# A change to a kernel

A Trainium2 kernel in raw Bass. Each change is traced through the code before it is run; then its result is given, and at the end why.

## The inputs

From the reference program:

~~~python
D_MODEL = 2048
BATCH = 1
SEQ = 256
DEPTH = 2
N_EVEN = (DEPTH + 1) // 2
N_ODD = DEPTH // 2
Q_BLOCK = 128
EPS = 1e-6
NEG_INF = -1e30
NSA_HEADS = 8
NSA_KV_HEADS = 2
NSA_GROUP = NSA_HEADS // NSA_KV_HEADS
NSA_HEAD_DIM = 128
CMP_LEN = 32
CMP_STRIDE = 16
CMP_HIDDEN = 256
SLC_LEN = 64
SLC_TOPN = 16
WINDOW = 512
MLA_HEADS = 8
MLA_Q_RANK = 512
MLA_KV_RANK = 512
MLA_NOPE = 128
MLA_ROPE = 64
MLA_V = 128
ROPE_THETA = 10000.0
FOX_HEADS = 16
FOX_HEAD_DIM = D_MODEL // FOX_HEADS
REL_BUCKETS = 32
REL_MAX_DIST = 4096
FFN_HIDDEN = ((8 * D_MODEL + 2) // 3 + 255) // 256 * 256
EVEN_SPLITS = (NSA_HEADS * NSA_HEAD_DIM, 3 * 2 * NSA_KV_HEADS * NSA_HEAD_DIM, 3 * NSA_HEADS,
               MLA_Q_RANK, MLA_KV_RANK, MLA_ROPE)
EVEN_IN = sum(EVEN_SPLITS)
EVEN_MIX = NSA_HEADS * NSA_HEAD_DIM + MLA_HEADS * MLA_V
FOX_SPLITS = (D_MODEL, D_MODEL, D_MODEL, FOX_HEADS, D_MODEL)
FOX_IN = sum(FOX_SPLITS)
kernel_name = 'hybrid_nsa_mla_fox_trunk'
~~~

The reference program's inputs, by name, type and shape:

~~~text
x: float32 [1, 256, 2048]
c: float32 [1, 2048]
positions: int32 [1, 256]
rel_bias: float32 [32, 8]
ada_w: float32 [2, 2048, 12288]
ada_b: float32 [2, 12288]
norm_mix: float32 [2, 2048]
norm_ffn: float32 [2, 2048]
ffn_w1: float32 [2, 2048, 5632]
ffn_w3: float32 [2, 2048, 5632]
ffn_w2: float32 [2, 5632, 2048]
even_w_in: float32 [1, 2048, 3672]
even_w_out: float32 [1, 2048, 2048]
nsa_gate_b: float32 [1, 24]
nsa_cmp_pos_k: float32 [1, 32, 128]
nsa_cmp_w1_k: float32 [1, 4096, 256]
nsa_cmp_w2_k: float32 [1, 256, 128]
nsa_cmp_pos_v: float32 [1, 32, 128]
nsa_cmp_w1_v: float32 [1, 4096, 256]
nsa_cmp_w2_v: float32 [1, 256, 128]
mla_q_norm: float32 [1, 512]
mla_w_uq: float32 [1, 512, 1536]
mla_kv_norm: float32 [1, 512]
mla_w_ukv: float32 [1, 512, 2048]
fox_w_in: float32 [1, 2048, 8208]
fox_w_out: float32 [1, 2048, 2048]
fox_f_b: float32 [1, 16]
fox_q_norm: float32 [1, 128]
fox_k_norm: float32 [1, 128]
final_norm: float32 [2048]
~~~

## The kernel

This version passes the check below. Parts that the changes do not touch are left out, as marked.

~~~python
from contextlib import ExitStack
import numpy as np
import concourse.bass as bass
import concourse.mybir as mybir
F32, F32R, BF16, I32 = mybir.dt.float32, mybir.dt.float32r, mybir.dt.bfloat16, mybir.dt.int32
ALU, ACT, AX = mybir.AluOpType, mybir.ActivationFunctionType, mybir.AxisListType
P, T, D, FF = 128, 256, 2048, 5632
KT = D // P
EPS, NEG = 1e-6, -1e30
RING = 4
SH1, SC1, G1, SH2, SC2, G2 = range(6)
# ... lines 12 to 18 stand in the diff
ADA_APART = (1, SH1)
ADA_BEFORE = dict(zip([v for v in ADA_DONE if v != ADA_APART][1:], [v for v in ADA_DONE if v != ADA_APART]))
BUCKET_FROM = [1, 2, 3, 4, 5, 6, 7, 8, 9, 10, 11, 12, 13, 14, 15, 16, 23, 32, 46, 64, 91, 128, 182, 256,
               363, 512, 725, 1024, 1449, 2048, 2897]
C_ID, C_UT, C_ONE, C_NEG, C_THR, C_INV, C_CM, C_CN = 0, 128, 256, 384, 512, 513, 545, 575
C_ALL = 605
V_C, V_MIX, V_FFN, V_QN, V_KVN, V_FQ, V_FK, V_PK = 0, 16, 48, 80, 84, 88, 89, 90
V_PV, V_ADA = 122, 154
def constants():
    c = np.zeros((P, C_ALL), np.float32)
    i = np.arange(P)
    c[:, C_ID:C_ID + P] = np.eye(P)
    c[:, C_UT:C_UT + P] = i[:, None] <= i[None, :]
    c[:, C_ONE:C_ONE + P] = 1.0
    c[:, C_NEG:C_NEG + P] = np.where(i[None, :] > i[:, None], NEG, 0.0)
    c[:, C_THR] = np.tile(np.array([NEG] + BUCKET_FROM, np.float32), 4)
    c[:, C_INV:C_INV + 32] = np.float32(10000.0) ** (-np.arange(32, dtype=np.float32) / np.float32(32))
    end = np.arange(N_CMP) * CMP_STRIDE + CMP_LEN - 1
    for tb in range(2):
        seen = end[None, :] <= (i + P * tb)[:, None]
        c[:, C_CM + 15 * tb:C_CM + 15 * tb + 15] = seen
        c[:, C_CN + 15 * tb:C_CN + 15 * tb + 15] = np.where(seen, 0.0, NEG)
    return c
class Unit:
    def __init__(self, kind, s, n, w_before, a_before, r_before, src=None, nk=0, cols=0, kt0=0, vec=None, kt=0):
        self.kind, self.s, self.n, self.w_before, self.a_before, self.r_before = kind, s, n, w_before, a_before, r_before
        self.src, self.nk, self.cols, self.kt0, self.vec, self.kt = src, nk, cols, kt0, vec, kt
        if kind == "a":
            self.vec, self.kt = ADA_ORDER[n]
class Chunk:
    def __init__(self, name, i, units, buf, before):
        self.name, self.i, self.units, self.buf, self.before = name, i, units, buf, before
        self.w = [u for u in units if u.kind == "w"]
# ... lines 52 to 55 left out
    def tick(self, ins, key, by=1):
# ... lines 57 to 64 left out
class Plan:
# ... lines 66 to 69 left out
    def unit(self, kind, **kw):
        u = Unit(kind, self.s, {"w": self.w, "a": self.a, "r": self.r}[kind], self.w, self.a, self.r, **kw)
        self.s += 1
        self.w += kind == "w"
        self.a += kind == "a"
        self.r += kind == "r"
        self.kinds.append(kind)
        return u
    def chunk(self, name, i, weights, ada=0, buf=None, early=()):
        units, done = [], 0
        for j, (src, nk, cols, kt0) in enumerate(weights):
            units.append(early[j] if j < len(early) else self.unit("w", src=src, nk=nk, cols=cols, kt0=kt0))
            while done < ada * (j + 1) // len(weights):
                units.append(self.unit("a"))
# ... lines 84 to 88 left out
class Up:
    def __init__(self, plan, layer, part, first, n, ada):
        self.vec = ADA_ORDER[plan.a][0] if ada else None
        assert not ada or ADA_ORDER[plan.a][1] == 0
        self.layer, self.first, self.n, self.ada = layer, first, n, ada
        self.key = ("up", layer, part)
        self.peel = int(part == 0)
        self.na = 4 if ada else 0
        self.s0, self.w0, self.a0, self.before = plan.s, plan.w, plan.a, list(plan.last)
        self.pattern = []
        for j in range(8):
            self.pattern.append(("w", j))
            if ada and j >= 4:
                self.pattern.append(("a", j - 4))
        assert len(self.pattern) % RING == 0
        assert plan.kinds[-RING:] == ["w"] * RING
        for i in range(n):
            for kind, j in self.pattern:
                u = plan.unit(kind, nk=4, cols=512)
                if i == j == 0 and kind == "w":
                    self.unit0 = u
        plan.last = [self.key + ("gate",), self.key + ("up",)]
    def at(self, kind, j):
        return self.pattern.index((kind, j))
class Machine:
    def __init__(self, nc, t, ctx, known):
# ... lines 115 to 128 left out
        self.RAW = sb("RAW", [P, RING, 2048])
        self.WHI = sb("WHI", [P, 2, 2048], F32R)
        self.WLO = sb("WLO", [P, 2, 2048], F32R)
        ((self.AHI, self.ALO), (_, self.XG), (self.O, self.BF, self.W2C, self.HCT, self.KCT, self.VCN),
         (_, self.KN, self.KRT, self.RP)) = overlay(
            [("AHI", [P, KT, T], F32R), ("ALO", [P, KT, T], F32R)],
            [("XG_ROOM", [P, KT, T], F32), ("XG", [P, KT, T], F32)],
# ... lines 136 to 138 left out
        (self.GHI, self.GLO), (self.XT, self.CQH, self.CQL), (self.QN, self.QR), (self.KT_F, self.V_F) = overlay(
            [("GHI", [P, KT, T], F32R), ("GLO", [P, KT, T], F32R)],
# ... lines 141 to 158 left out
        self.COND = sb("COND", [P, KT])
        self.GS = sb("GS", [P, 4, KT])
        self.SHM = sb("SHM", [P, 4, KT])
        self.MD = sb("MD", [P, KT])
# ... lines 163 to 192 left out
        self.PS = ctx.enter_context(nc.psum_tensor("PS", [P, 8, 512], F32))
        self.ID, self.UT, self.ONE = (self.CON[:, c:c + P] for c in (C_ID, C_UT, C_ONE))
        self.raw_full = [ctx.enter_context(nc.semaphore(f"raw_full{i}")) for i in range(RING)]
        self.make_plan(t)
    def __getitem__(self, name):
        if name not in self.signals:
            self.signals[name] = Signal(self.ctx.enter_context(self.nc.semaphore(name)),
                                        self.known.get(name) if self.known else None)
        return self.signals[name]
    def acc(self, buf):
        return self.PS[:, 2 * buf:2 * buf + 2, :]
    def tps(self, k):
        return self.PS[:, 4 + 2 * k:6 + 2 * k, :].rearrange("p a (b t) -> p (a b) t", t=T)
    def x_turned(self, g):
        return self.PS[:, 2 * (g % 2):2 * (g % 2) + 2, :].rearrange("p a (b t) -> p (a b) t", t=T)
    def scaled_rows(self, g):
        return (self.ST, self.S2)[g % 2][:].rearrange("p a (b t) -> p (a b) t", t=T)
    def rows_key(self, c, tb):
        return c.key if tb else (c.key, 0)
    def adder(self, vec):
        return self.ACC2 if vec == ADA_APART else self.ACC
    def make_plan(self, t):
        plan = self.plan = Plan()
        def rows(w, cols, n, per=4, tiles=KT):
            return [(w[k * P:(k + per) * P, cols:cols + n].rearrange("(k p) n -> p k n", p=P), per, n, k)
                    for k in range(0, tiles, per)]
        win, wout, fin, fout = (t[n][0] for n in ("even_w_in", "even_w_out", "fox_w_in", "fox_w_out"))
        self.prologue, self.opening = [], []
        for kt in range(KT):
            if kt >= KT - 2:
# ... lines 223 to 229 stand in the diff
            (tuple(win[:, a:b].rearrange("(k p) n -> p k n", p=P) for a, b in ((2560, 2584), (3608, 3672))), KT, 88, 0)]))
        self.cmp_in = [[plan.unit("r", src=src, nk=nk, cols=cols, kt0=kt0) for src, nk, cols, kt0 in rows(t[n][0], 0, 256, per=8, tiles=32)]
                       for n in ("nsa_cmp_w1_k", "nsa_cmp_w1_v")]
        self.nsa_ada = [plan.unit("a") for _ in range(8)]
        self.mla_in = ([plan.chunk("mla", i, rows(t["mla_w_uq"][0], 384 * i, 384, tiles=4), 1) for i in range(4)]
                       + [plan.chunk("mla", 4 + i, rows(t["mla_w_ukv"][0], 512 * i, 512, tiles=4), 1) for i in range(4)])
        self.mla_ada = [plan.unit("a") for _ in range(8)]
        self.even_out = [plan.chunk("out0", i, rows(wout, 512 * i, 512), (3, 3, 2, 0)[i]) for i in range(4)]
        def ffn(layer, ada_up, ada_down):
            parts = []
            for k, (first, n) in enumerate(((0, 4), (4, 4), (8, 3))):
                up = Up(plan, layer, k, first, n, ada_up[k])
                down = []
                for i in range(4):
                    ws = [(t["ffn_w2"][layer][512 * (first + c):512 * (first + c + 1), 512 * i:512 * i + 512]
                           .rearrange("(k p) n -> p k n", p=P), 4, 512, 4 * ((c + 1) % n)) for c in range(n)]
                    down.append(plan.chunk(f"down{layer}{k}", i, ws, ada_down[k][i]))
                parts.append((up, down))
            return parts
        none = (0, 0, 0, 0)
        self.ffns = [ffn(0, (True, True, True), ((3, 3, 2, 0), (3, 3, 2, 0), (2, 1, 1, 0)))]
        self.fox_kind = [("q", 0), ("f", 0), ("k", 0), ("v", 0)] + [(kind, part) for part in (1, 2, 3) for kind in "qkv"]
        self.fox_at = {kp: s for s, kp in enumerate(self.fox_kind)}
        self.fox_in = [plan.chunk("fox", s, rows(fin, 3 * D, 16, per=KT) if kind == "f" else rows(fin, D * "qkv".index(kind) + 512 * part, 512), 1)
                       for s, (kind, part) in enumerate(self.fox_kind)]
        self.fox_g = [plan.chunk("fox_g", i, rows(fin, 3 * D + 16 + 512 * i, 512), (3, 2, 3, 2)[i], buf=(i + 1) % 2) for i in range(4)]
        self.fox_out = [plan.chunk("out1", i, rows(fout, 512 * i, 512), (3, 3, 3, 0)[i], buf=(i + 1) % 2) for i in range(4)]
# ... lines 257 to 263 stand in the diff
        self.norm_of = {"out0": 1, "down02": 2, "out1": 3, "down12": "final"}
        order = [("even_in", i) for i in range(7)] + [("cmp", 0), ("cmp", 1)]
        order += [("mla", i) for i in range(6)] + [("rope", i) for i in range(3)] + [("mla", 6), ("mla", 7)] + [("even_o", g) for g in range(4)]
        for layer in range(2):
            order += [("norm", 2 * layer + 1, g) for g in range(4)]
            for k in range(3):
                order += [("up", layer, k), ("up", layer, k, "last")]
            if layer == 0:
                order += [("norm", 2, g) for g in range(4)] + [("fox", s) for s, (kind, _) in enumerate(self.fox_kind) if kind in "qk"]
                order += [("fox_g", i) for i in range(4)]
        self.before_batch = dict(zip(order[1:], order[:-1]))
    def freed_by(self, key):
        name, i = key[0], key[1]
        if name == "even_in":
            return ("st_copied", key) if i < 3 else ("nv_ready", key) if i < 5 else ("st_ready", key) if i < 7 else ("gk_kept", key)
        if name == "up":
            return ("silu_done", key) if key[-1] == "gate" else ("st_ready", key[:3] + ("last",))
        if name == "mla":
            return ("heads_kept", key)
        if name == "fox":
            return ({"q": "st_ready", "k": "st_ready", "v": "heads_kept", "f": "fz_ready"}[self.fox_kind[i][0]], key)
        if name == "fox_g":
            return ("og_ready", key)
        if name == "cmp":
# ... lines 288 to 294 stand in the diff
        if key[0] == "norm":
            return ("tf_ready", key + (None,))
        if key in (("even_in", 5), ("even_in", 6)):
            return ("tf_ready", key)
        if key[0] in ("even_o", "up", "fox_g"):
            return ("lo_split", key)
        return ("t_read", key)
    def w_view(self, tile, u):
        return tile[:, (u.s if tile is self.RAW else u.n) % (RING if tile is self.RAW else 2), 0:u.nk * u.cols]
def flat(tile):
    return tile.rearrange("p a b -> p (a b)")
def sync_program(block, nc, t, out, m):
    @block.sync
    def _(sp):
        kinds = m.plan.kinds
        def load(u):
            if u.s >= RING:
                if kinds[u.s - RING] == "r":
                    sp.wait_ge(m["row_used"].sem, u.r_before - sum(k == "r" for k in kinds[u.s - RING + 1:u.s]))
                elif kinds[u.s - RING] == "w":
                    sp.wait_ge(m["lo_ready"].sem, u.w_before - sum(k == "w" for k in kinds[u.s - RING + 1:u.s]))
                else:
                    sp.wait_ge(m["ada_used"].sem, u.a_before - sum(k == "a" for k in kinds[u.s - RING + 1:u.s]))
            slot, full = u.s % RING, m.raw_full[u.s % RING]
            if u.src is None:
                (layer, seg), kt = u.vec, u.kt
                sp.dma_start(m.RAW[:, slot, :], t["ada_w"][layer][P * kt:P * kt + P, D * seg:D * seg + D]).then_inc(full, 16)
                return
            dst = m.w_view(m.RAW, u).rearrange("p (k n) -> p k n", n=u.cols)
# ... lines 324 to 332 left out
        def load_up(up):
            w1, w3 = t["ffn_w1"][up.layer], t["ffn_w3"][up.layer]
            layer, seg = up.vec or (0, 0)
            def turn(i, first):
                for j, (kind, n) in enumerate(up.pattern):
                    held, k = up.pattern[j - RING]
                    ago = j < RING
                    if first and ago:
                        sp.wait_ge(m["lo_ready"].sem, up.w0 - (RING - 1 - j))
# ... lines 342 to 345 left out
                    slot = (up.s0 + j) % RING
                    if kind == "a":
                        at = slice(P * n, P * n + P) if first else bass.ds(i * (4 * P) + P * n, P)
                        sp.dma_start(m.RAW[:, slot, :], t["ada_w"][layer][at, D * seg:D * seg + D]).then_inc(m.raw_full[slot], 16)
                    else:
                        at = slice(512 * up.first, 512 * up.first + 512) if first else bass.ds(i * 512 + 512 * up.first, 512)
                        src = (w1 if n < 4 else w3)[512 * (n % 4):512 * (n % 4) + 512, at]
                        sp.dma_start(m.RAW[:, slot, :].rearrange("p (k n) -> p k n", n=512),
# ... lines 354 to 358 left out
        for u in m.prologue[:RING]:
# ... lines 360 to 362 left out
        for u in m.prologue[RING:]:
            load(u)
        for c in m.even_in:
            for u in c.units:
                if u not in m.opening:
# ... lines 368 to 395 left out
def gpsimd_program(block, nc, t, out, m):
    @block.gpsimd
    def _(pool):
        m["zeroed"].tick(pool.memset(m.RBS, 0.0), "shifted")
        m["zeroed"].tick(pool.memset(m.TBL, 0.0), "table")
        rows = [t["ada_b"][layer:layer + 1, D * seg:D * seg + D] for layer, seg in ((0, G1), (0, G2), (1, G1), (1, G2))]
# ... lines 402 to 407 left out
        pool.wait_ge(m["ada_sum"].sem, m["ada_sum"].at(((1, G2), 3)))
        m["gain_full"].tick(pool.dma_start(m.ACC[:], t["final_norm"].rearrange("(a n) -> a n", a=1).to_broadcast([P, D])), 0, 16)
        pool.wait_ge(m["gain_full"].sem, m["gain_full"].at(0))
def scalar_program(block, nc, t, out, m):
    @block.scalar
    def _(act):
        A = nc.scalar.activation
        def wait(name, key):
            act.wait_ge(m[name].sem, m[name].at(key))
        prepared = set()
        def hi(u):
# ... lines 419 to 421 left out
            act.wait_ge(m.raw_full[u.s % RING], 16 * (u.s // RING + 1))
            if isinstance(u.src, tuple):
                wait(f"kr_full{u.s % RING}", u.kt0)
            if u.n >= 2:
                act.wait_ge(m["w_used"].sem, u.n - 1)
            A(m.w_view(m.WHI, u), m.w_view(m.RAW, u), ACT.Copy).then_inc(m["hi_ready"].sem, 1)
# ... lines 428 to 470 left out
        def keep_x(n, i):
# ... lines 472 to 476 left out
            for j in range(4):
                kt = 4 * i + j
                src = m.PS[:, 6:8, P * j:P * j + P] if i == 3 else m.tps(i % 2)[:, j, :].rearrange("p (b t) -> p b t", b=2)
                m["xg_kept"].tick(A(m.XG[:, kt, :].rearrange("p (b t) -> p b t", b=2), src, ACT.Copy, scale=m.GS[:, n, kt:kt + 1]), ("norm", n, i))
# ... lines 481 to 487 left out
        def highs(n, g, tb=None):
# ... lines 489 to 492 left out
            for j in range(4):
                kt = 4 * g + j
                m["hi_split"].tick(A(m.AHI[:, kt, cols], m.scaled_rows(g)[:, j, cols], ACT.Identity, bias=m.SHM[:, n, kt:kt + 1]), ("norm", n, g, tb, j))
# ... lines 496 to 508 left out
        for at, src in ((V_C, t["c"].rearrange("a (k p) -> (a k) p", p=P)),
                        (V_MIX, t["norm_mix"].rearrange("a (k p) -> (a k) p", p=P)),
                        (V_FFN, t["norm_ffn"].rearrange("a (k p) -> (a k) p", p=P)),
                        (V_QN, t["mla_q_norm"].rearrange("a (k p) -> (a k) p", p=P)),
                        (V_KVN, t["mla_kv_norm"].rearrange("a (k p) -> (a k) p", p=P)),
                        (V_FQ, t["fox_q_norm"]), (V_FK, t["fox_k_norm"]), (V_PK, t["nsa_cmp_pos_k"][0])):
# ... lines 515 to 519 left out
        m["silu_done"].tick(A(m.COND[:], m.VC[:, V_C:V_C + KT], ACT.Silu), "cond")
# ... lines 521 to 537 left out
        for u in m.opening:
            hi(u)
        wait("gs_ready", 0)
        for kt in range(KT):
            m["hi_split"].tick(A(m.AHI[:, kt, :], m.XG[:, kt, :], ACT.Identity, scale=m.GS[:, 0, kt:kt + 1], bias=m.SHM[:, 0, kt:kt + 1]), ("norm", 0, kt))
# ... lines 543 to 560 left out
        for i in range(2):
            act.wait_ge(m["row_used"].sem, m.cmp_in[i][-1].n + 1)
# ... lines 563 to 614 left out
        def ffn(parts, key, then, come, norm_in):
            for k, (up, down) in enumerate(parts):
# ... lines 617 to 620 left out
                def hi_at(i, j):
                    s = up.at("w", j) if j < 8 else per
                    act.wait_ge(m.raw_full[(up.s0 + s) % RING], i * (16 * per // RING) + 16 * ((up.s0 + s) // RING + 1))
                    act.wait_ge(m["w_used"].sem, i * 8 + (up.w0 + j - 1))
                    A(m.WHI[:, (up.w0 + j) % 2, :], m.RAW[:, (up.s0 + s) % RING, :], ACT.Copy).then_inc(m["hi_ready"].sem, 1)
# ... lines 626 to 671 left out
        def fox_first(c):
# ... lines 673 to 680 left out
            kind, part = m.fox_kind[c.i]
            if kind == "f":
# ... lines 683 to 686 left out
            elif kind == "v":
# ... lines 688 to 719 left out
def tensor_program(block, nc, t, out, m):
    @block.tensor
    def _(pe):
        mm, turn = nc.tensor.matmul, nc.tensor.transpose
        def wait(name, key):
            pe.wait_ge(m[name].sem, m[name].at(key))
        def product(u_n, nk, cols, stat, dst, first, last, rows=(0, 1)):
            whi, wlo = (w[:, u_n % 2, 0:nk * cols].rearrange("p (k n) -> p k n", n=cols) for w in (m.WHI, m.WLO))
            for k in range(nk):
                for tb in rows:
                    xh, xl = stat(k, tb)
                    mm(dst(tb), xh, whi[:, k, :], start=first and k == 0, stop=False)
                    mm(dst(tb), xh, wlo[:, k, :], start=False, stop=False)
                    ins = mm(dst(tb), xl, whi[:, k, :], start=False, stop=last and k == nk - 1)
# ... lines 734 to 739 left out
        def turned_product(u, stat, dst, first, last):
            whi, wlo = (w[:, u.n % 2, 0:u.nk * u.cols].rearrange("p (k n) -> p k n", n=u.cols) for w in (m.WHI, m.WLO))
            for k in range(u.nk):
                xh, xl = stat(k, None)
                mm(dst, whi[:, k, :], xh, start=first and k == 0, stop=False)
                mm(dst, wlo[:, k, :], xh, start=False, stop=False)
                ins = mm(dst, whi[:, k, :], xl, start=False, stop=last and k == u.nk - 1)
            return ins
        def unit(c, j, stat, ready, rows=(0, 1)):
            u = c.w[j]
            if j == 0 and c.before:
                wait(*m.freed_by(c.before))
            if ready:
                wait(*ready)
            pe.wait_ge(m["lo_ready"].sem, u.n + 1)
            if c.key in (("even_in", 7), ("fox", m.fox_at["f", 0])):
                turned_product(u, stat, m.acc(c.buf)[0:u.cols, 0, 0:T], j == 0, j == len(c.w) - 1).then_inc(m["w_used"].sem, 1)
                return
            ins = product(u.n, u.nk, u.cols, stat, lambda tb: m.acc(c.buf)[0:P if len(rows) == 2 else 30, tb, 0:u.cols],
                          j == 0, j == len(c.w) - 1, rows)
            ins.then_inc(m["w_used"].sem, 1)
        def finish(v):
            pe.wait_ge(m["ada_used"].sem, ADA_DONE[v])
            acc = m.adder(v)
            if v[1] in (G1, G2):
                if v == (1, G1):
                    wait("t_read", ("fox", m.fox_at["k", 3]))
                for q in range(4):
                    if q >= 2:
                        wait("row_read", (v, q - 2))
                    m["ada_sum"].tick(mm(m.PS[:, 6 + q % 2, :], m.ONE, acc[:, 512 * q:512 * q + 512], start=True, stop=True), (v, q))
            else:
                bank = m.sum_bank(v)
                for j in range(KT):
                    ins = mm(m.PS[:, bank, j:j + 1], acc[:, P * j:P * j + P], m.ONE[:, 0:1], start=True, stop=True)
                m["ada_sum"].tick(ins, (v, 3))
        def batch(key, blocks, k=0, st=True):
            if st:
                wait(m.staged_by(key), key)
            earlier = m.before_batch.get(key)
# ... lines 780 to 811 left out
        def spread(n, tb):
# ... lines 813 to 815 left out
            m["spread_done"].tick(mm(m.PS[:, 4 + tb, 0:P], m.ONE, m.DG[:, tb, :], start=True, stop=True), (n, tb))
# ... lines 817 to 835 left out
        def first_unit(n, u_n, dst):
            whi, wlo = (w[:, u_n % 2, :].rearrange("p (k n) -> p k n", n=512) for w in (m.WHI, m.WLO))
            for tb in range(2):
                for k in range(4):
                    wait("lo_split", ("norm", n, 0, tb, k))
                    xh, xl = (a[:, k, P * tb:P * tb + P] for a in (m.AHI, m.ALO))
                    mm(dst(tb), xh, whi[:, k, :], start=k == 0, stop=False)
                    mm(dst(tb), xh, wlo[:, k, :], start=False, stop=False)
                    ins = mm(dst(tb), xl, whi[:, k, :], start=False, stop=False)
# ... lines 845 to 847 left out
        def opening_unit(c, j):
# ... lines 849 to 851 left out
            for k in range(4):
                kt = u.kt0 + k
                wait("lo_split", ("norm", 0, kt))
                for tb in range(2):
                    xh, xl = (a[:, kt, P * tb:P * tb + P] for a in (m.AHI, m.ALO))
                    dst = m.acc(c.buf)[:, tb, :]
                    mm(dst, xh, whi[:, k, :], start=kt == 0, stop=False)
                    mm(dst, xh, wlo[:, k, :], start=False, stop=False)
                    ins = mm(dst, xl, whi[:, k, :], start=False, stop=kt == KT - 1)
            ins.then_inc(m["w_used"].sem, 1)
        def run(chunks, stat, ready, after=lambda c: None, rows=(0, 1), between=lambda c, j: None):
            for i, c in enumerate(chunks):
                if c.key in m.finish_at:
                    if c.i == 3:
                        wait("xg_kept", ("norm", m.norm_of[c.key[0]], 1))
                    finish(m.finish_at[c.key])
                out = c.key[0] in m.norm_of
                for j, u in enumerate(c.w):
# ... lines 870 to 881 left out
                    unit(c, j, stat(c, u), ready(c, j), rows)
                    if out and c.i and j == 0:
                        x_turn(m.norm_of[c.key[0]], c.i - 1)
                    if j == min(1, len(c.w) - 1) and i:
                        after(chunks[i - 1])
                    between(c, j)
            after(chunks[-1])
        wait("con_full", 0)
        wait("vec_full", "all")
        for (at, n), rows in zip(((0, V_PV), (V_PV, 32), (V_ADA, 96), (V_ADA + 96, 96)), m.VROWS):
            ins = turn(m.PS[:, 4, at:at + n], rows[0:n, :], m.CON[0:n, C_ID:C_ID + n])
        m["vec_turned"].tick(ins, 0)
        def bias_piece(q):
            wait("oh_ready", q)
            if q:
                wait("bias_kept", q - 1)
            for i in range(16):
                for a in range(3):
                    ins = mm(m.PS[:, 7, 32 * i:32 * i + 32], m.OH[q % 2][:, i, :], m.TBL[:, a].rearrange("p g h -> p (g h)"),
                             start=a == 0, stop=a == 2)
            m["bias_sum"].tick(ins, q)
        def x_raw(g):
            if g == 0:
                wait("x_full", "all")
            if g >= 2:
                wait("xg_ready", g - 2)
            for j in range(4):
                for tb in range(2):
                    at = 512 * g + P * j
                    ins = turn(m.x_turned(g)[:, j, P * tb:P * tb + P], m.X[:, tb, at:at + P], m.ID)
            m["t_done"].tick(ins, ("norm", 0, g))
        def spread_both():
# ... lines 914 to 930 stand in the diff
        run(m.even_in, lambda c, u: halves(m.AHI, m.ALO, u.kt0), lambda c, j: None, even_after)
        finish((0, G1))
        wait("gk_kept", ("even_in", 7))
        for tb in range(2):
            ins = turn(m.PS[:, 4, P * tb:P * tb + 88], m.GK[:, P * tb:P * tb + P], m.CON[0:88, C_ID:C_ID + 88])
        m["gk_turned"].tick(ins, 0)
        for i, units in enumerate(m.cmp_in):
            wait("cmp_b", i)
            wait(*m.freed_by(("even_in", 6 + i)))
            for u in units:
                pe.wait_ge(m.raw_full[u.s % RING], 16 * (u.s // RING + 1))
                for k in range(u.nk):
                    ins = mm(m.PS[0:30, 2 * i, 0:256], m.BF[:, i, u.kt0 + k, :], m.RAW[:, u.s % RING, 256 * k:256 * k + 256],
                             start=u.kt0 + k == 0, stop=u.kt0 + k == 31)
                m["row_used"].tick(ins, u.n)
        for i in range(2):
            batch(("cmp", i), [(m.tps(0)[:, j, 0:30], m.ST[0:30, 0, P * j:P * j + P], 30) for j in range(2)])
            wait("t_read", ("cmp", i))
            wait("w2c_full", "all")
            if i == 0:
                for k in range(2):
                    ins = mm(m.PS[:, 6, 0:30], m.W2C[:, 0, k, :], m.HCT[:, k, :], start=k == 0, stop=k == 1)
            else:
                wait("kct_ready", 0)
                for g in range(2):
                    for k in range(2):
                        ins = mm(m.PS[0:15, 6, P * g:P * g + P], m.HCT[:, k, 15 * g:15 * g + 15], m.W2C[:, 1, k, :], start=k == 0, stop=k == 1)
            m["cmp_out"].tick(ins, i)
        wait("vcn_ready", 0)
        for tb in range(2):
            for h in range(8):
                at = 15 * (8 * tb + h)
                ins = mm(m.PS[:, 0, at:at + 15], m.XT[:, h, P * tb:P * tb + P], m.KCT[:, 15 * (h // 4):15 * (h // 4) + 15], start=True, stop=True)
# ... lines 964 to 971 left out
        for tb, pt in enumerate((flat(m.TF[:]), flat(m.ST[:]))):
            for h in range(8):
                blk = 2 * h + tb
                ins = mm(m.PS[:, 4 + blk // 4, P * (blk % 4):P * (blk % 4) + P], pt[0:15, P * h:P * h + P], m.VCN[0:15, h // 4, :], start=True, stop=True)
        m["cmp_pv"].tick(ins, 0)
        wait("cmp_o", 0)
        def scores(p):
# ... lines 979 to 981 left out
            for j in range(2):
                h = h0 + j
                bank = m.PS[:, 2 * (p % 2) + j, :]
                for tb in range(2):
# ... lines 986 to 991 left out
                    ins = mm(bank[:, at:at + n], q, k, start=True, stop=not extra)
                    if extra:
                        ins = mm(bank[:, at:at + n], *extra, start=False, stop=True)
# ... lines 995 to 1003 left out
        def values(p):
# ... lines 1005 to 1008 left out
            for j in range(2):
# ... lines 1010 to 1016 left out
                mm(m.PS[:, 6, 256 * j:256 * j + P], pt[:, 0:P], v[0], start=True, stop=True)
                o = m.PS[:, 6, 256 * j + P:256 * j + 256]
                mm(o, pt[:, P:2 * P], v[0], start=True, stop=False)
                ins = mm(o, pt[:, 2 * P:3 * P], v[1], start=False, stop=True)
# ... lines 1021 to 1045 left out
        attend(8, 12, lambda p: finish((0, SC2)) if p == 8 else None)
# ... lines 1047 to 1051 left out
        def ffn(parts, n_norm):
            for k, (up, down) in enumerate(parts):
                st, td = m["st_ready"], m["t_done"]
                s0, st0, lo0 = m["silu_done"].at(up.key + ("base",)), st.at(up.key) - up.peel, m["lo_split"].at(up.key) - up.peel
                if up.key in m.finish_at:
                    finish(m.finish_at[up.key])
# ... lines 1058 to 1093 left out
                n_next = m.norm_of.get(down[0].key[0])
                for c in down:
                    if c.key in m.finish_at:
                        if c.i == 3:
                            wait("xg_kept", ("norm", n_next, 1))
                        finish(m.finish_at[c.key])
                    for j, u in enumerate(c.w):
# ... lines 1101 to 1108 left out
                        unit(c, j, halves(m.GHI, m.GLO, u.kt0), None)
# ... lines 1110 to 1114 left out
        def fox_scores(p):
# ... lines 1116 to 1118 left out
            for j in range(2):
                h = m.pairs[p][1] + j
                bank = m.PS[:, 4 + j, :]
                for tb in range(2):
                    qs, n, at = slice(P * tb, P * tb + P), P + P * tb, P * tb
                    mm(bank[:, at:at + n], m.QT_F[:, h, qs], m.KT_F[:, h, 0:n], start=True, stop=False)
                    mm(bank[:, at:at + n], m.CON[0:16, C_ID + h:C_ID + h + 1].to_broadcast([16, P]), m.CUMT[:, 0:n], start=False, stop=False)
                    ins = mm(bank[:, at + n - P:at + n], m.IDB[:], m.NEGB[:], start=False, stop=True)
            m["qk_done"].tick(ins, p)
        def fox_values(p):
            wait("pt_ready", p)
            wait("heads_kept", ("fox", m.fox_at["v", (p - 12) // 2]))
            for j in range(2):
# ... lines 1132 to 1134 left out
                mm(m.PS[:, 4, 256 * j:256 * j + P], pt[:, 0:P], v[0], start=True, stop=True)
                o = m.PS[:, 4, 256 * j + P:256 * j + 256]
                mm(o, pt[:, P:2 * P], v[0], start=True, stop=False)
                ins = mm(o, pt[:, 2 * P:3 * P], v[1], start=False, stop=True)
# ... lines 1139 to 1144 left out
        def cumulate():
            wait("ls_kept", 0)
            mm(m.PS[:, 4, 0:16], m.UT, m.Z[:, 3, 0, :], start=True, stop=True)
            mm(m.PS[:, 4, 16:32], m.ONE, m.Z[:, 3, 0, :], start=True, stop=False)
            m["cum_done"].tick(mm(m.PS[:, 4, 16:32], m.UT, m.Z[:, 3, 1, :], start=False, stop=True), 0)
# ... lines 1150 to 1154 left out
        def fox_after(c):
            if c.key[0] == "fox_g" or c.key[0] == "fox" and m.fox_kind[c.i][0] in "qk":
                if c.key == ("fox_g", 0):
                    wait("row_read", ((1, G1), 3))
# ... lines 1159 to 1180 left out
def vector_program(block, nc, t, out, m):
    @block.vector
    def _(dve):
        V = nc.vector
        TS, TT, STT = V.tensor_scalar, V.tensor_tensor, V.scalar_tensor_tensor
        def wait(name, key):
            dve.wait_ge(m[name].sem, m[name].at(key))
# ... lines 1188 to 1192 left out
        def lo(u):
# ... lines 1194 to 1199 left out
            TT(m.w_view(m.WLO, u), m.w_view(m.RAW, u), m.w_view(m.WHI, u).bitcast(F32), ALU.subtract).then_inc(m["lo_ready"].sem, 1)
        def ada(u):
            v, kt, acc = u.vec, u.kt, m.adder(u.vec)
            dve.wait_ge(m.raw_full[u.s % RING], 16 * (u.s // RING + 1))
            raw = m.RAW[:, u.s % RING, :]
            if kt == 0:
                if v in ADA_BEFORE:
                    wait("ada_sum", (ADA_BEFORE[v], 3))
                TS(acc[:], raw, m.COND[:, 0:1], None, ALU.mult).then_inc(m["ada_used"].sem, 1)
            else:
                dve.wait_ge(m["ada_used"].sem, u.n)
                STT(out=acc[:], in0=raw, scalar=m.COND[:, kt:kt + 1], in1=acc[:], op0=ALU.mult, op1=ALU.add).then_inc(m["ada_used"].sem, 1)
        def finish(v):
            layer, seg = v
            n = 2 * layer + (seg >= SH2)
            if seg in (G1, G2):
                wait("grow_bias", 2 * layer + (seg == G2))
                for q in range(4):
                    wait("ada_sum", (v, q))
                    row = m.GROW[:, 512 * q:512 * q + 512]
                    m["row_read"].tick(TT(row, m.PS[:, 6 + q % 2, :], row, ALU.add), (v, q))
                dve.wait_ge(m["row_read"].sem, m["row_read"].value)
                return
            wait("ada_sum", (v, 3))
            modulate(layer, seg, n, m.PS[:, m.sum_bank(v), 0:KT])
        def modulate(layer, seg, n, total):
            bias = m.VC[:, V_ADA + 96 * layer + KT * seg:V_ADA + 96 * layer + KT * seg + KT]
            if seg in (SH1, SH2):
                m["sum_read"].tick(TT(m.SHM[:, n, :], total, bias, ALU.add), (layer, seg))
                dve.wait_ge(m["sum_read"].sem, m["sum_read"].value)
                m["sh_ready"].tick(V.tensor_copy(m.MARK, m.SHM[:, n, 0:1]), n)
                dve.wait_ge(m["sh_ready"].sem, m["sh_ready"].value)
            else:
                gain = m.VC[:, (V_MIX if seg == SC1 else V_FFN) + KT * layer:][:, 0:KT]
                m["sum_read"].tick(TT(m.MD[:], total, bias, ALU.add), (layer, seg))
                dve.wait_ge(m["sum_read"].sem, m["sum_read"].value)
                m["gs_ready"].tick(STT(out=m.GS[:, n, :], in0=m.MD[:], scalar=1.0, in1=gain, op0=ALU.add, op1=ALU.mult), n)
                dve.wait_ge(m["gs_ready"].sem, m["gs_ready"].value)
        def chunk_done(c):
            dve.wait_ge(m["w_used"].sem, c.w[-1].n + 1)
        def run(chunks, first=lambda c: None, second=lambda c: None, then=(), between=lambda c, j: None, last=None):
            for i, c in enumerate(chunks):
                seen = 0
                for u in c.units:
                    if u.kind == "a":
                        ada(u)
# ... lines 1246 to 1253 left out
                    if seen == 1 and c.key in m.finish_at:
                        finish(m.finish_at[c.key])
# ... lines 1256 to 1301 left out
        link(TS(m.ANG[:, 2:4, :], m.ANG[:, 2:4, :], 12582912.0, None, ALU.subtract))
        for part in (6.28125, 0.0019350051879882812, 3.0199159819567e-07):
            link(STT(out=m.ANG[:, 0:2, :], in0=m.ANG[:, 2:4, :], scalar=-part, in1=m.ANG[:, 0:2, :], op0=ALU.mult, op1=ALU.add))
        link(TS(m.ANG[:, 0:2, :], m.ANG[:, 0:2, :], float(np.float32(3.1415925)), float(np.float32(-3.1415925)), ALU.min, ALU.max))
        link(STT(out=m.ANG[:, 2:4, :], in0=m.ANG[:, 0:2, :], scalar=-1.0, in1=m.ANG[:, 0:2, :], op0=ALU.mult, op1=ALU.min))
        m["ang_ready"].tick(TS(m.ANG[:, 2:4, :], m.ANG[:, 2:4, :], np.pi / 2, None, ALU.add), 0)
        for a, (src, rest) in enumerate(((m.DL, m.DL2), (m.DL2, m.DL3), (m.DL3, None))):
            for g in range(4):
                ins = V.tensor_copy(m.TBL[32 * g:32 * g + 32, a, g, :], src[32 * g:32 * g + 32, :])
            link(ins)
            if rest is not None:
                for g in range(4):
                    s = slice(32 * g, 32 * g + 32)
                    ins = TT(rest[s, :], src[s, :], m.TBL[s, a, g, :], ALU.subtract)
                link(ins)
        def steps(q):
            tb, i0 = (0, 16 * q) if q < 2 else (1, 16 * (q - 2))
            if q >= 2:
                wait("bias_sum", q - 2)
            for i in range(16):
                ins = TS(m.OH[q % 2][:, i, :], m.POST[:, P * tb:P * tb + P], m.PSG[:, i0 + i:i0 + i + 1], m.CON[:, C_THR:C_THR + 1],
                         ALU.subtract, ALU.is_ge)
            m["oh_ready"].tick(ins, q)
        def keep_bias(q):
            tb, s0 = (0, 64 * q) if q < 2 else (1, 64 * (q - 2))
            wait("bias_sum", q)
            dst = m.BIAS[:, :, P * tb + s0:P * tb + s0 + 64].rearrange("p h s -> p s h")
            m["bias_kept"].tick(V.tensor_copy(dst, m.PS[:, 7, :].rearrange("p (s h) -> p s h", h=8)), q)
        inverse_root(("norm", 0), 2, D)
# ... lines 1331 to 1347 stand in the diff
            ins = TT(m.BIAS[:, :, at:at + P], m.BIAS[:, :, at:at + P], after, ALU.add)
# ... lines 1349 to 1356 stand in the diff
                wait("lo_split", ("norm", 0, kt - 4))
            m["tf_ready"].tick(TS(m.TF[:, kt % 4, :], m.XG[:, kt, :], m.GS[:, 0, kt:kt + 1], m.SHM[:, 0, kt:kt + 1], ALU.mult, ALU.add), ("norm", 0, kt))
        modulated(0)
        for kt in range(KT):
            if kt + 1 < KT:
                modulated(kt + 1)
            wait("tf_ready", ("norm", 0, kt))
            split_lo(("norm", 0, kt), m.ALO[:, kt, :], m.TF[:, kt % 4, :], m.AHI[:, kt, :])
        def even_first(c):
            if c.i == 7:
                chunk_done(c)
                dve.wait_ge(m["lo_split"].sem, m["lo_split"].value)
                m["gk_kept"].tick(V.tensor_copy(m.GK, m.acc(c.buf)[0:88, 0, 0:T]), c.key)
            elif c.i >= 5:
                inverse_root(c.key, 2, 512)
                wait("t_done", m.before_batch[c.key])
                for tb in range(2):
                    m["st_ready"].tick(TS(m.ST[:, tb, :], m.acc(c.buf)[:, tb, :], m.RS[:, 3, tb:tb + 1], None, ALU.mult), c.key)
        def even_second(c):
            if c.i == 7:
                return
            wait("t_done", c.key)
            if c.i < 3:
                m["t_read"].tick(V.tensor_copy(m.XT[:, 4 * c.i:4 * c.i + 4, :], m.tps(0)), c.key)
            elif c.i < 5:
                at = 12 + 2 * (c.i - 3)
                m["t_read"].tick(V.tensor_copy(m.XT[:, at:at + 2, :], m.tps(0)[:, 0:2, :]), c.key)
            else:
                at, gain = 4 * (c.i - 5), (V_QN, V_KVN)[c.i - 5]
# ... lines 1386 to 1390 left out
        finish((0, G1))
# ... lines 1392 to 1494 left out
        def nsa_between(p):
            ada(m.nsa_ada[p])
# ... lines 1497 to 1529 left out
        def mla_between(p):
            if p == 8:
                finish((0, SC2))
            ada(m.mla_ada[2 * (p - 8)])
        attend(8, 12, mla_between, lambda p: ada(m.mla_ada[2 * (p - 8) + 1]))
# ... lines 1535 to 1584 left out
        def lows(n, g, tb=None):
            cols = slice(0, T) if tb is None else slice(P * tb, P * tb + P)
            for j in range(4):
                kt = 4 * g + j
                wait("hi_split", ("norm", n, g, tb, j))
                key = ("norm", n, g, None) if tb is None else ("norm", n, g, tb, j)
                m["lo_split"].tick(STT(out=m.ALO[:, kt, cols], in0=m.scaled_rows(g)[:, j, cols], scalar=m.SHM[:, n, kt:kt + 1],
                                       in1=m.AHI[:, kt, cols].bitcast(F32), op0=ALU.add, op1=ALU.subtract), key)
# ... lines 1593 to 1612 left out
        def ffn(parts, then, come, norm_in):
            for k, (up, down) in enumerate(parts):
                following = (parts[k + 1][0].unit0,) if k < 2 else then
                s0, t0, h0 = m["silu_done"].at(up.key + ("base",)), m["t_done"].at(up.key) - up.peel, m["hi_split"].at(up.key) - up.peel
                if up.key in m.finish_at:
                    finish(m.finish_at[up.key])
                def clear():
                    if up.ada:
                        wait("ada_sum", (ADA_BEFORE[up.vec], 3))
                        link(V.memset(m.ACC[:], 0.0))
                per = len(up.pattern)
                def lo_at(i, s, j):
                    dve.wait_ge(m["hi_ready"].sem, i * 8 + (up.w0 + j + 1))
                    dve.wait_ge(m["w_used"].sem, i * 8 + (up.w0 + j - 1))
                    TT(m.WLO[:, (up.w0 + j) % 2, :], m.RAW[:, (up.s0 + s) % RING, :], m.WHI[:, (up.w0 + j) % 2, :].bitcast(F32), ALU.subtract).then_inc(m["lo_ready"].sem, 1)
                def hidden(i, first):
                    for s, (kind, j) in list(enumerate(up.pattern))[1:] + [(per, ("w", 8))]:
                        slot, full = (up.s0 + s) % RING, 16 * ((up.s0 + s) // RING + 1)
                        if kind == "a":
                            if first and j == 0:
                                clear()
                            dve.wait_ge(m.raw_full[slot], i * (16 * per // RING) + full)
                            dve.wait_ge(m["ada_used"].sem, i * 4 + (up.a0 + j))
                            col = slice(j, j + 1) if first else bass.ds(i * 4 + j, 1)
                            STT(out=m.ACC[:], in0=m.RAW[:, slot, :], scalar=m.COND[:, col], in1=m.ACC[:],
# ... lines 1638 to 1675 left out
                for c in down:
                    seen = 0
                    for u in c.units:
                        if u.kind == "a":
                            ada(u)
# ... lines 1681 to 1685 left out
                        if seen == 1 and c.key in m.finish_at:
                            finish(m.finish_at[c.key])
# ... lines 1688 to 1693 left out
                        if seen == len(c.w) and c.i and m.norm_of.get(c.key[0]) == "final":
# ... lines 1695 to 1705 left out
        def fox_first(c):
# ... lines 1707 to 1716 left out
            kind, part = m.fox_kind[c.i]
            if kind in "qk":
# ... lines 1719 to 1724 left out
            elif kind == "f":
# ... lines 1726 to 1730 left out
        def fox_second(c):
            if c.key[0] == "fox_g":
                split_lo(c.key, m.GLO[:, 4 * c.i:4 * c.i + 4, :], m.tps(1), m.GHI[:, 4 * c.i:4 * c.i + 4, :])
            elif c.key[0] == "fox" and m.fox_kind[c.i][0] in "qk":
                kind, part = m.fox_kind[c.i]
                wait("t_done", c.key)
                dst, gain = (m.QT_F, V_FQ) if kind == "q" else (m.KT_F, V_FK)
# ... lines 1738 to 1783 left out
def declare(nc, arrays):
    t = {n: nc.dram_tensor("in_" + n, a.shape, mybir.dt.from_np(a.dtype), kind="ExternalInput").ap() for n, a in arrays.items()}
    return t, nc.dram_tensor("out", (1, T, D), F32, kind="ExternalOutput").ap()
# ... lines 1787 to 1797 left out
~~~

## The check

Each version is built for the chip and then run in the instruction-level simulator with its race detector on. The run must end, and the outputs must be finite and agree with the reference within bounds. A version can fail by a data race, a semaphore race, a deadlock, NaN or inf, wrong values, a read of memory that it has not written, or a refusal by the build. The simulator fills memory that was never written with NaN and refuses most reads of bytes that still belong to an earlier tile. The race detector takes semaphore waits and drains, with what follows from them, as order. Queue order serves between TensorE's matmuls and transposes, except in the row-tile case below; on another engine it does not order a compute instruction's write after an earlier compute instruction's read, whatever the distance. It also counts as data races, when nothing orders them, two engines on one PSUM bank and 32-partition quadrant, reads included; two matmuls from different row tiles of one tiling mode into one bank and quadrant; and two Pool instructions in which different Q7 cores both read or both write the same 16 partitions, the cores being counted from each operand's start partition. A wait on an engine's compute instruction covers its earlier compute instructions. Most reads of SBUF or PSUM bytes last written under another tensor's name are refused, padding included.

## Change 1, to the kernel above

~~~diff
--- before.py
+++ after.py
@@ -12,7 +12,7 @@
 N_CMP, CMP_LEN, CMP_STRIDE = 15, 32, 16
 NSA_SCALE, MLA_SCALE, FOX_SCALE = 128 ** -0.5, 192 ** -0.5, 128 ** -0.5
 ADA_ORDER = [((layer, seg), kt) for layer, seg, a, b in (
-    (0, G1, 0, 16), (0, SC2, 0, 16), (0, SH2, 0, 16), (0, G2, 0, 16),
+    (0, SH1, 0, 16), (0, G1, 0, 16), (0, SC2, 0, 16), (0, SH2, 0, 16), (0, G2, 0, 16),
     (1, SH1, 0, 8), (1, SC1, 0, 16), (1, SH1, 8, 16), (1, SC2, 0, 16), (1, G1, 0, 16), (1, SH2, 0, 16), (1, G2, 0, 16))
     for kt in range(a, b)]
 ADA_DONE = {vec: n + 1 for n, (vec, kt) in enumerate(ADA_ORDER) if kt == KT - 1}
@@ -223,7 +223,7 @@
                 src, nk, cols, kt0 = rows(win, 0, 512)[kt - (KT - 2)]
                 self.opening.append(plan.unit("w", src=src, nk=nk, cols=cols, kt0=kt0))
                 self.prologue.append(self.opening[-1])
-            self.prologue += [plan.unit("r", vec=(0, seg), kt=kt) for seg in (SC1, SH1)]
+            self.prologue += [plan.unit("a"), plan.unit("r", vec=(0, SC1), kt=kt)]
         self.even_in = [plan.chunk("even_in", i, rows(win, 512 * i + (24 if i > 4 else 0), 512), (2, 2, 2, 3, 3, 2, 2)[i],
                                    early=self.opening if i == 0 else ()) for i in range(7)]
         self.even_in.append(plan.chunk("even_in", 7, [
@@ -257,7 +257,7 @@
         during = {("fox", 4): 0, ("fox", 5): 1, ("fox", 7): 2, ("fox", 8): 3, ("fox", 10): 4, ("fox", 11): 5, ("fox_g", 0): 6, ("fox_g", 1): 7}
         self.pair_in = {key: 12 + p for key, p in during.items()}
         self.ffns.append(ffn(1, (True, False, False), (none, none, none)))
-        assert plan.a == len(ADA_ORDER) and plan.r == 2 * KT + 8
+        assert plan.a == len(ADA_ORDER) and plan.r == KT + 8
         self.pairs = [(n, h) for n in ("sel", "win", "mla") for h in (0, 2, 4, 6)] + [("fox", h) for h in range(0, 16, 2)]
         self.finish_at = {("down00", 0): (0, G2), ("down01", 0): (1, SC1), ("down02", 0): (1, SH1), ("fox_g", 1): (1, G1), ("down10", 0): (1, G2),
                           ("out0", 3): (0, SH2), ("down02", 3): (1, SC2), ("out1", 3): (1, SH2)}
@@ -288,7 +288,7 @@
             return ("st_copied", key)
         return ("y_read", key)
     def sum_bank(self, v):
-        return 7 if v == (0, SC2) else 6
+        return {(0, SH1): 4, (0, SC2): 7}.get(v, 6)
     def staged_by(self, key):
         return "st_copied" if key[0] in ("cmp", "mla") or key in [("even_in", i) for i in range(5)] else "st_ready"
     def t_freed_by(self, key):
@@ -914,17 +914,17 @@
             wait("diag_ready", 0)
             m["spread_done"].tick(mm(m.PS[:, 5, 0:T], m.ONE, m.DGF, start=True, stop=True), 0)
         wait("silu_done", "cond")
-        side = {8: lambda: (x_raw(0), x_raw(1)), 10: spread_both, 14: lambda: (x_raw(2), x_raw(3))}
-        side.update({16 + 2 * q: lambda q=q: bias_piece(q) for q in range(6)})
+        side = {4: lambda: (x_raw(0), x_raw(1), spread_both()), 6: lambda: (x_raw(2), x_raw(3))}
+        side.update({7 + q: lambda q=q: bias_piece(q) for q in range(6)})
         for k, u in enumerate([u for u in m.prologue if u.kind == "r"]):
             pe.wait_ge(m.raw_full[u.s % RING], 16 * (u.s // RING + 1))
             for j in range(KT):
-                at = KT * (u.vec[1] == SH1) + j
-                ins = mm(m.PS[:, 6, at:at + 1], m.RAW[:, u.s % RING, P * j:P * j + P], m.COND[:, u.kt:u.kt + 1],
-                         start=k == j == 0, stop=k == 2 * KT - 1 and j == KT - 1)
+                ins = mm(m.PS[:, 6, j:j + 1], m.RAW[:, u.s % RING, P * j:P * j + P], m.COND[:, u.kt:u.kt + 1],
+                         start=k == j == 0, stop=k == KT - 1 and j == KT - 1)
             m["row_used"].tick(ins, ("ada", k))
             if k in side:
                 side[k]()
+        finish((0, SH1))
         def even_after(c):
             if c.i < 7:
                 staged(c.key, (0, P) if c.i in (3, 4) else range(0, 512, P))
@@ -1331,17 +1331,27 @@
         for tb in range(2):
             ins = TS(m.DG[:, tb, :], m.ID, m.RS[:, 3, tb:tb + 1], None, ALU.mult)
         m["diag_ready"].tick(ins, 0)
+        shifts = [u for u in m.prologue if u.kind == "a"]
+        for u in shifts[:3]:
+            ada(u)
         steps(0)
-        steps(1)
+        ada(shifts[3])
         wait("spread_done", 0)
         link(V.tensor_copy(m.RSP, m.PS[:, 5, 0:T]))
         for g in range(4):
             wait("t_done", ("norm", 0, g))
             m["xg_ready"].tick(TT(m.XG[:, 4 * g:4 * g + 4, :], m.x_turned(g), m.RSP.unsqueeze(1).to_broadcast([P, 4, T]), ALU.mult), g)
+            if g == 1:
+                ada(shifts[4])
+        ada(shifts[5])
+        steps(1)
         for q in range(6):
+            ada(shifts[6 + q])
             keep_bias(q)
             if q < 4:
                 steps(q + 2)
+        for u in shifts[12:]:
+            ada(u)
         dve.wait_ge(m["bias_kept"].sem, m["bias_kept"].value)
         after = m.CON[:, C_NEG:C_NEG + P].unsqueeze(1).to_broadcast([P, 8, P])
         for at in (0, T):
@@ -1349,8 +1359,8 @@
         link(ins)
         for u in m.opening:
             lo(u)
-        wait("row_used", ("ada", 2 * KT - 1))
-        modulate(0, SH1, 0, m.PS[:, 6, KT:2 * KT])
+        wait("row_used", ("ada", KT - 1))
+        finish((0, SH1))
         modulate(0, SC1, 0, m.PS[:, 6, 0:KT])
         def modulated(kt):
             if kt >= 4:
~~~

### Trace

1. Hunks in order.
- `ADA_ORDER` gains `(0, SH1, 0, 16)` in front, so `ADA_DONE` and every "a" index shift by 16.
- The prologue emits `plan.unit("a")`, then an "r" unit for SC1, per kt. It had emitted two "r" units.
- The assertion becomes `plan.r == KT + 8`.
- `sum_bank` maps (0, SH1) to bank 4, (0, SC2) to 7 and the rest to 6.
- The TensorE prologue runs 16 "r" units into bank 6 columns 0..15, with side work moved to k = 4, 6 and 7..12, then `finish((0, SH1))`.
- VectorE interleaves `ada(shifts[...])` with `steps`, the XG products and `keep_bias`. `steps(1)` moves down.
- VectorE calls `finish((0, SH1))` after `lo` of the opening units, in place of a `modulate` on bank 6 columns 16..31.

2. Counts. "a" grows by 16 units and `ADA_ORDER` grows by 16 entries, so `plan.a == len(ADA_ORDER)` still balances. "r" is 16 in the prologue and 2 × 4 in `cmp_in`, which gives 24 = KT + 8. In `Up`, `ADA_ORDER[plan.a][1] == 0` sees both sides shifted by 16, so the kt = 0 alignment is unchanged. These assertions hold.

3. Ring positions, from `s` counting up from 0. For kt = 0..13, a_kt has s = 2kt and r_kt has s = 2kt + 1, filling 0..27. At kt = 14 the opening unit comes first: w0 at s = 28, a14 at 29, r14 at 30. At kt = 15: w1 at 31, a15 at 32, r15 at 33.

4. First trips of the SP queue. s = 0..3 load without a slot wait. s = 4 (a2) has `kinds[0]` = "a" and waits `ada_used` for a_before 2 minus one "a" at s = 2, which is 1. s = 5 (r2) waits `row_used` ≥ 2 − 1 = 1. In general a_k needs a_{k−2} used, and because SP issues in order, r_k also needs a_{k−2}.

5. Can the new side work at k = 4 block? r4 (s = 9) follows a4's load, which needs a2. VectorE runs `for u in shifts[:3]: ada(u)` before anything that waits on TensorE here. `x_raw(0)` and `x_raw(1)` have no `xg_ready` wait, and `diag_ready` is ticked ahead of the shifts. So `spread_done` arrives, while VectorE does `steps(0)` and a3. This closes.

6. Middle trips. After g = 1, VectorE runs `ada(shifts[4])`. r6's load sits behind a6's, which needs a4, so TensorE reaches side 6; `x_raw(2)` and `x_raw(3)` need `xg_ready` 0 and 1, both ticked. VectorE's wait for `t_done` at g = 2 is met. Then come a5 and `steps(1)`. `bias_piece(q)` sits at k = 7 + q and its "r" needs a_{5+q}; VectorE has done a_{6+q} before `keep_bias(q)`. At q = 5 that is r12 needing a10, with a11 already done. These trips run.

7. Last trips, `for u in shifts[12:]: ada(u)`, that is a12..a15.
- a12 (s = 24): `kinds[20]` is a10, done.
- a13 (s = 26): `kinds[22]` is a11, done.
- w0 (s = 28): `kinds[24]` is a12; the wait is `ada_used` ≥ 14 − 1 = 13, met once a12 is done.
- a14 (s = 29): `kinds[25]` is r12; the wait is `row_used` ≥ 14 − 1 = 13, met after r12.
- r14 (s = 30): `kinds[26]` is a13; `ada_used` ≥ 15 − 1 = 14, met.
- w1 (s = 31): `kinds[27]` is r13; `row_used` ≥ 15 − 1 = 14, met.
- a15 (s = 32): `kinds[28]` is "w", so the branch is `sp.wait_ge(m["lo_ready"].sem, u.w_before - ...)`. w_before is 2 and one "w" lies in s = 29..31, which gives `lo_ready` ≥ 1.

8. Who raises `lo_ready` to 1? The opening unit's increment is in VectorE's `lo(u)`: `TT(m.w_view(m.WLO, u), ...).then_inc(m["lo_ready"].sem, 1)`. The call is `for u in m.opening: lo(u)`. In the new text it stands after `for u in shifts[12:]: ada(u)`, the `bias_kept` wait and the BIAS additions.

9. What does VectorE wait for at a15? `ada` has `dve.wait_ge(m.raw_full[u.s % RING], 16 * (u.s // RING + 1))`, so slot 0 must reach 16 × 9 = 144. The earlier loads into slot 0 are s = 0, 4, ..., 28, eight loads giving 128. Only the s = 32 load brings 144, and SP has not issued it, because SP stands at `lo_ready` ≥ 1.

10. Could another path break the cycle? ScalarE's `hi(u)` for the opening units can run on s = 28 and s = 31, but it raises `hi_ready`, not `lo_ready`. The other printed `lo_ready` increments, in `lo_at` and later `lo` calls, are on the same VectorE stream, further on. TensorE waits on r15 (s = 33), which SP would load after s = 32, so it is stuck as well. In the old order s = 32 was an "r" unit read by TensorE, and VectorE ran `lo(u)` before its wait on the last row; moving the reader of s = 32 onto VectorE ahead of `lo` closes the loop.

11. Remaining places. The bank 4 sum has 16 one-column matmuls, and `finish` waits on `ada_used` ≥ 16; bank 6 keeps its own 16 columns, with one start at k = j = 0. The `(0, G1)` start waits `ada_sum` of (0, SH1), which TensorE ticks. The first `ada` now reads COND early on VectorE; whether an earlier wait orders ScalarE's Silu before it depends on omitted lines, so this remains only a possibility.

12. Weighing. The possible COND ordering gap rests on unprinted lines. The cycle SP (s = 32 waits `lo_ready` ≥ 1) → VectorE `lo` of w0, queued behind `ada` of a15 → slot 0 at 144 → SP is in printed code and holds on every schedule. The forecast is that the run should stop in a deadlock in the prologue.

Verdict before the run: it deadlocks (chance of passing: 3 in 100).

### Result

The version deadlocked.

~~~text
DeadlockException: Deadlock detected!
simulate(): machine quiescent with 52 timeline(s) still parked — deadlock:
  core 0 I-116: parked on SemWait { wait: SyncWait { sync_type: semaphore, id: 108, ant_name: Some("lo_ready"), wait_mode: sem_ge_imm, wait_value: Some(1), wait_reg: None }, receive_overhead_ns: 0 }
  core 0 I-13145: parked on SemWait { wait: SyncWait { sync_type: semaphore, id: 100, ant_name: Some("raw_full0"), wait_mode: sem_ge_imm, wait_value: Some(144), wait_reg: None }, receive_overhead_ns: 11 }
  core 0 I-1468: parked on SemWait { wait: SyncWait { sync_type: semaphore, id: 118, ant_name: Some("y_added"), wait_mode: sem_ge_imm, wait_value: Some(5), wait_reg: None }, receive_overhead_ns: 8 }
  core 0 I-1526: parked on SemWait { wait: SyncWait { sync_type: semaphore, id: 132, ant_name: Some("gs_ready"), wait_mode: sem_ge_imm, wait_value: Some(1), wait_reg: None }, receive_overhead_ns: 8 }
[cut]
~~~

## Trying a fix

Steps 7 to 9 found this deadlock. `I-116` waits for `lo_ready` ≥ 1 and `I-13145` for `raw_full0` ≥ 144, the a15 load. `lo` must precede `ada(shifts[15])`. The possible `COND` gap in step 11 is closed by a wait on `silu_done`.

~~~diff
--- before.py
+++ after.py
@@ -1333,4 +1333,5 @@
         m["diag_ready"].tick(ins, 0)
         shifts = [u for u in m.prologue if u.kind == "a"]
+        wait("silu_done", "cond")
         for u in shifts[:3]:
             ada(u)
@@ -1351,6 +1352,9 @@
             if q < 4:
                 steps(q + 2)
-        for u in shifts[12:]:
+        for u in shifts[12:15]:
             ada(u)
+        for u in m.opening:
+            lo(u)
+        ada(shifts[15])
         dve.wait_ge(m["bias_kept"].sem, m["bias_kept"].value)
         after = m.CON[:, C_NEG:C_NEG + P].unsqueeze(1).to_broadcast([P, 8, P])
@@ -1358,6 +1362,4 @@
             ins = TT(m.BIAS[:, :, at:at + P], m.BIAS[:, :, at:at + P], after, ALU.add)
         link(ins)
-        for u in m.opening:
-            lo(u)
         wait("row_used", ("ada", KT - 1))
         finish((0, SH1))
~~~

Both opening weights are loaded at s = 28 and 31, before a15 at s = 32, so their `lo` calls can run first and SP can go on. The parked `gs_ready` ≥ 1 wait is likely ScalarE's, after both `hi` calls. The `silu_done` wait needs nothing that VectorE does later. The remaining risk is a fault hidden by the deadlock, such as an omitted overlay of `ACC` or a bank 4 conflict. Chance of passing: 82 in 100.

The patched version passed the check.

The run confirms that moving both `lo` calls ahead of `ada(shifts[15])` cures the deadlock; the patched version was not run on a chip. It keeps the whole change. The `silu_done` wait was not tested alone: it rests on left-out lines, so the run shows neither that a gap existed nor that the wait is needed, only that it does not block.

## Why change 1 failed

The deciding rule comes from the code: each engine's stream waits in order, so an engine cannot wait for a load that its own later increment has to release. In the kernel before the change, s = 32 was an "r" unit read by TensorE, and VectorE ran `lo` before its wait on the last row. The Trainium skill's page on debugging hangs lists unsatisfiable semaphore waits as a cause, so a chip would hang too (not run).

The trace in hindsight. The forecast of the trace was right, and steps 7 to 9 decided it.

The recount of the ring positions, the waits 13, 13, 14, 14 and 1 in step 7, and the side work in steps 5 and 6 agrees with the code.

Step 11's doubt about COND rested on left-out lines. The patched version adds a wait there, so its pass does not tell whether the order was already present. The bank 4 sum and the shifted `ADA_ORDER` stand in the patched version and raised no fault in the simulator.

To carry over. When a change gives units in a shared load ring to another engine, recompute for each load which earlier unit held its slot and who frees it. Check that neither the new load nor one ahead of it in the loading queue needs, directly or through another engine, an increment that the engine waiting for the load owes later in its own stream.
